# A change to a kernel

A Trainium2 kernel in raw Bass. Each change is traced through the code before it is run; then its result is given, and at the end why.

## The inputs

From the reference program:

~~~python
D_MODEL = 1024
BATCH = 1
SEQ = 256
DEPTH = 2
DEC_BATCH = 1
DEC_SEQ = 1024
PAST_LEN = 512
GRID_W = 64
HEAD_DIM = 64
NA_HEADS = 4
NA_KH = 8
NA_KW = 16
DIFF_HEADS = 4
DIFF_QK_DIM = 32
DIFF_V_DIM = 2 * DIFF_QK_DIM
FNET_GROUPS = 4
FNET_GROUP_DIM = 64
SWA_HEADS = 4
SWA_KV_HEADS = 2
SWA_WINDOW = 128
D_FF = 4 * D_MODEL
Q_BLOCK = 128
ROPE_BASE = 10000.0
NORM_EPS = 1e-6
NEG_INF = -1e30
NA_WIDTH = NA_HEADS * HEAD_DIM
DIFF_QK_WIDTH = DIFF_HEADS * 2 * DIFF_QK_DIM
DIFF_WIDTH = DIFF_HEADS * DIFF_V_DIM
FNET_WIDTH = FNET_GROUPS * FNET_GROUP_DIM
SWA_WIDTH = SWA_HEADS * HEAD_DIM
SWA_KV_WIDTH = SWA_KV_HEADS * HEAD_DIM
MIX_WIDTH = NA_WIDTH + DIFF_WIDTH + FNET_WIDTH + SWA_WIDTH
IN_WIDTH = 3 * NA_WIDTH + 2 * DIFF_QK_WIDTH + DIFF_WIDTH + FNET_WIDTH + SWA_WIDTH + 2 * SWA_KV_WIDTH
kernel_name = 'hybrid_diffusion_prefix_trunk_step'
~~~

The reference program's inputs, by name, type and shape:

~~~text
x_prompt: float32 [1, 256, 1024]
x_sample: float32 [1, 1024, 1024]
cache_na_k: float32 [1, 2, 512, 4, 64]
cache_na_v: float32 [1, 2, 512, 4, 64]
cache_diff_k: float32 [1, 2, 512, 4, 64]
cache_diff_v: float32 [1, 2, 512, 4, 64]
cache_swa_k: float32 [1, 2, 512, 2, 64]
cache_swa_v: float32 [1, 2, 512, 2, 64]
c: float32 [1, 1024]
c_ctx: float32 [1024]
w_ada: float32 [2, 1024, 6144]
b_ada: float32 [2, 6144]
norm1_g: float32 [2, 1024]
norm2_g: float32 [2, 1024]
w_in: float32 [2, 1024, 2304]
na_rpb: float32 [2, 4, 15, 31]
diff_lq1: float32 [2, 32]
diff_lk1: float32 [2, 32]
diff_lq2: float32 [2, 32]
diff_lk2: float32 [2, 32]
diff_subln_g: float32 [2, 64]
w_fourier: float32 [2, 256, 256]
swa_sink: float32 [2, 4]
w_out: float32 [2, 1024, 1024]
w_mlp1: float32 [2, 1024, 4096]
w_mlp2: float32 [2, 4096, 1024]
final_g: float32 [1024]
~~~

## The kernel

This version passes the check below. Parts that the changes do not touch are left out, as marked.

~~~python
import math
from collections import namedtuple
from contextlib import ExitStack
import numpy as np
import concourse.bass as bass
from concourse import mybir
F32 = mybir.dt.float32
F32R = mybir.dt.float32r
ALU = mybir.AluOpType
ACT = mybir.ActivationFunctionType
AX = mybir.AxisListType
P = 128
D = 1024
# ... lines 14 to 16 left out
TOK = LAT + SEQ
KEYS = LAT + PAST + SEQ
GRID_W, NA_KH, NA_KW = 64, 8, 16
# ... lines 20 to 26 left out
CHUNKS = [(0, 512), (512, 512), (1024, 256)]
NCH = len(CHUNKS)
# ... lines 29 to 35 left out
BR, BC = 2 * NA_KH - 1, 2 * NA_KW - 1
# ... lines 37 to 63 left out
    for kind, d in enumerate((32, HD)):
# ... lines 65 to 99 left out
    for v, (kind, h2, s) in enumerate((("B", 0, 0), ("B", 0, 1), ("B", 1, 0), ("B", 1, 1),
                                       ("A", 0, 0), ("D", 0, 0), ("A", 1, 0), ("D", 1, 0))):
# ... lines 102 to 150 left out
JOBS = attention_jobs()
NJ = len(JOBS)
# ... lines 153 to 155 left out
    return len(key_steps(JOBS[j][0], JOBS[j][3]))
PIECES = sum(n_pieces(j) for j in range(NJ))
STEPS = sum(n_steps(j) for j in range(NJ))
# ... lines 159 to 165 stand in the diff
    for j in range(NJ):
        n = n_steps(j)
        out += [(j, list(range(i, min(i + 2, n)))) for i in range(0, n, 2)]
    return out
SLOTS = slots()
NS = len(SLOTS)
FIRST_SLOT = [next(s for s in range(NS) if SLOTS[s][0] == j) for j in range(NJ)] + [NS]
SLOT_OF = {STEP0[j] + i: s for s, (j, steps) in enumerate(SLOTS) for i in steps}
def piece_slots():
    need = [0] * NS
    for j in range(NJ):
        for s in range(max(FIRST_SLOT[j] - PIECE_LEAD, 0), NS):
            need[s] = max(need[s], PIECE0[j + 1])
# ... lines 179 to 192 left out
ROW_AT = [max(FIRST_SLOT[j] - ROW_LEAD, -1) for j in range(NJ)]
assert all(MAXIMA_AT[j] < ROW_AT[j] or ROW_AT[j] < 0 for j in range(NJ)) and len(set(ROW_AT)) == NJ
TAKE_AT = [FIRST_SLOT[j + 1] + 1 for j in range(NJ)]
def third(s):
    return 2 * (s % 3)
# ... lines 198 to 200 left out
def piece_banks(g):
    s = next(s for s in range(NS) if g in SLOT_PIECES[s])
    first = (third(s + 1), 7)
    rest = (third(s - 1), third(s - 1) + 1)
    return first if g == SLOT_PIECES[s][0] else rest
def sum_groups():
    gs = []
    for j, (kind, _, _, c, _) in enumerate(JOBS):
        n = n_steps(j)
        g = 2 * SUM_SLOTS if kind == "B" and c < 2 else n
# ... lines 211 to 213 left out
NSUM = len(SUMS)
SUM_FIRST = {j: g for g, (j, i0, _) in enumerate(SUMS) if i0 == 0}
SUM_LAST = {j: g for g, (j, _, i1) in enumerate(SUMS) if i1 == n_steps(j)}
# ... lines 217 to 233 stand in the diff
    last, free = {}, {}
    for what, n, x, banks in order:
        free[what, n, x] = {last[b] for b in banks if b in last}
# ... lines 237 to 239 left out
def opens_sum(s):
    j, i0, _ = SUMS[SUM_OF[s]]
    return s == STEP0[j] + i0
# ... lines 243 to 245 left out
MORE = [g for g, (_, i0, _) in enumerate(SUMS) if i0]
# ... lines 247 to 253 left out
        form, kind, what = IN_UNITS[u]
        c0, n = CHUNKS[c]
# ... lines 256 to 271 left out
    for u, (form, kind, what) in enumerate(IN_UNITS):
# ... lines 273 to 364 left out
REST_DMAS = [{"B": 0, "A": 2, "D": 3}[JOBS[v * NCH][0]] + 3 * VALUES_FIRST[v] for v in range(NV)]
# ... lines 366 to 369 left out
PAIRS = [v for v in range(NV) if JOBS[v * NCH][0] != "B"]
NAO, NAO_RING = (len(PAIRS) + 2) * NCH - 3, 2
STORED_B = (len(PAIRS) - 1) * NCH
def ring_uses(l, idx):
    return (l * NAO + idx) // NAO_RING
def ring_slot(l, idx):
    return (l * NAO + idx) % NAO_RING
def ring_total(l, s, idx=NAO):
# ... lines 378 to 388 stand in the diff
B_STORED = [sum(1 for g in GROUPS if g.get("hi", -1) % 2 == b and 0 <= g.get("hi", -1) <=
                max(x["hi"] for x in GROUPS if "hi" in x and x["kind"] == "B")) for b in range(2)]
N_USES = [sum(1 for i in range(NN) if i % 2 == b) for b in range(2)]
# ... lines 392 to 394 left out
OUT_LAST = [2 * (NU_OUT * 2 + UNITS_AT[2].index(u) + 1) for u in range(NU_OUT)]
# ... lines 396 to 429 left out
def trunk(nc, I, O):
    ctx = ExitStack()
    ctx.enter_context(nc.allow_non_contiguous_dma(reason="small vectors are laid over the partitions"))
    def sem(name):
        return ctx.enter_context(nc.semaphore(name))
# ... lines 435 to 469 left out
    zero8 = put("zero8", [P, 8])
# ... lines 471 to 473 left out
    lam_s = put("lam_s", [P, 8])
    lam_i = put("lam_i", [P, 1])
    sub_g = put("sub_g", [P, 2])
    sink_c = put("sink_c", [P, 4])
# ... lines 478 to 511 left out
    mps, off = at("mps", [P, 2, 2, 4, 4], F32, MAX0)
# ... lines 513 to 585 left out
    o_b, off = at("o_b", [P, 2, TOK], F32, off)
    o_ad, off = at("o_ad", [P, TOK], F32, off)
# ... lines 588 to 604 left out
    rden = put("rden", [P, TOK])
    p_sink = put("p_sink", [P, 512])
    sn_t = [prob[x // 2][:, x % 2] for x in range(2 * NCH - 1)] + [p_sink]
    ao_hi = [put(f"ao_hi{i}", [P, 512], F32R) for i in range(NAO_RING)]
    ao_lo = [put(f"ao_lo{i}", [P, 512], F32R) for i in range(NAO_RING)]
# ... lines 610 to 652 left out
    a_init, a_tab, identr_rdy = sem("a_init"), sem("a_tab"), sem("identr_rdy")
# ... lines 654 to 659 left out
    s1_full, s1_max, m_col, m_rowp, m_rdy = sem("s1_full"), sem("s1_max"), sem("m_col"), sem("m_rowp"), [sem(f"m_rdy{i}") for i in range(3)]
    s2_full, s2_add, p_rdy, pv_done = sem("s2_full"), sem("s2_add"), sem("p_rdy"), sem("pv_done")
    sink_p, o_mul, o_free = sem("sink_p"), sem("o_mul"), sem("o_free")
    p_add, den_full, den_ev, den_more = sem("p_add"), sem("den_full"), sem("den_ev"), sem("den_more")
# ... lines 664 to 674 stand in the diff
                                                 sem("mlo_rdy"))
    y_full, y_ev, y_out = sem("y_full"), sem("y_ev"), sem("y_out")
    def pair_index(v, c):
        return PAIRS.index(v) * NCH + c if v < NV - 1 else NAO - NCH + c
    def settle(e):
        e.sem_inc(seen, 1)
    def barrier(e, k):
        settle(e)
        e.drain().then_inc(phase, 1)
        e.wait_ge(phase, 5 * k)
        settle(e)
# ... lines 686 to 689 left out
    def load_first(e, l, x):
        q, k = head_tiles(l, 0)[x]
        for row, pq, pk in ((0, 0, 0), (32, 1, 0), (64, 0, 1)):
            e.dma_start(q[row:row + 32].bitcast(F32), s_q["B"][pq, x * 64:x * 64 + 32]).then_inc(early_in[x], 16)
            e.dma_start(k[row:row + 32].bitcast(F32), s_k["B"][pk, x * 64:x * 64 + 32]).then_inc(early_in[x], 16)
        e.dma_start(k[96:97].bitcast(F32), ones_row(KEYS)).then_inc(early_in[x], 16)
    def load_head(e, l, v):
        kind, h2, half, _, _ = JOBS[v * NCH]
        b = v % 2
        if v >= 2:
            e.wait_ge(s2_full, l * STEPS + STEP0[(v - 1) * NCH])
        S, R = head_in[b], rest_in[b]
        if kind == "B":
            for x, (q, k) in enumerate(head_tiles(l, v)):
                r0 = (2 * h2 + x) * 64 + half * 32
                for row, pq, pk in ((32 * x, 0, 0), (32 - 32 * x, 1, 0), (64, 0, 1)):
                    e.dma_start(q[row:row + 32].bitcast(F32), s_q["B"][pq, r0:r0 + 32]).then_inc(S, 16)
                    e.dma_start(k[row:row + 32].bitcast(F32), s_k["B"][pk, r0:r0 + 32]).then_inc(S, 16)
# ... lines 708 to 710 left out
        for part, q, k, sm in ((0, q1[b], k1[b], S), (1, q2[b], k2[b], R)):
            e.dma_start(q.bitcast(F32), s_q[kind][part, h2 * P:(h2 + 1) * P]).then_inc(sm, 16)
            if kind == "A":
                e.dma_start(k.bitcast(F32), s_k["A"][part, h2 * P:(h2 + 1) * P]).then_inc(sm, 16)
            else:
                for x in range(2):
                    e.dma_start(k[x * 64:(x + 1) * 64].bitcast(F32), s_k["D"][part, h2 * 64:(h2 + 1) * 64]).then_inc(sm, 16)
    def load_bias(eng, l, h2, w):
        tab, sm = ((na_q, bq_in), (na_k, bk_in))[w]
        for x in range(2):
            for half, c0, r, n in BIAS_PARTS[w]:
                eng.dma_start(tab[half * 64:half * 64 + 64, x, c0:c0 + n * GRID_W],
                              s_toe[l, 2 * h2 + x, w, :, r * GRID_W:(r + n) * GRID_W]).then_inc(sm, 16)
    def load_values(e, l, v):
        kind, h2, _, _, _ = JOBS[v * NCH]
        S, w = rest_in[v % 2], VALUES_OF[v]
        if w >= 2:
            e.wait_ge(pv_done, l * STEPS + STEP0[(v - 1) * NCH])
        c0, n = {"A": (h2 * P, P), "B": (256 + h2 * P, P), "D": (896 + h2 * HD, HD)}[kind]
# ... lines 730 to 749 left out
    def hi_unit(pool, l, n, slot, prev):
# ... lines 751 to 754 left out
        pool.tensor_scalar(w_hi[slot], stage, 1.0, 0.0, ALU.mult, ALU.add).then_inc(whi_rdy, 1)
    def lo_unit(dve, l, n, slot):
        dve.wait_ge(whi_rdy, l * U_LAYER + n + 1)
        dve.tensor_tensor(w_lo[slot], stage, w_hi[slot].bitcast(F32), ALU.subtract).then_inc(wlo_rdy, 1)
# ... lines 759 to 780 left out
        c0, n = CHUNKS[c]
# ... lines 782 to 785 left out
        c0, n = CHUNKS[c]
# ... lines 787 to 792 left out
    def add_square(pool, nn, c, x):
# ... lines 794 to 799 left out
        pool.tensor_tensor(total, total, T.sq[x % 2][:, :n], ALU.add).then_inc(n_acc, 1)
# ... lines 801 to 813 left out
        c0, n = CHUNKS[c]
# ... lines 815 to 833 left out
        c0, n = CHUNKS[c]
# ... lines 835 to 845 left out
        c0, n = CHUNKS[c]
# ... lines 847 to 867 left out
    def _(sp):
# ... lines 869 to 894 left out
        for l in range(DEPTH):
# ... lines 896 to 915 left out
            def store(g):
# ... lines 917 to 935 left out
                if g["form"] != "n":
                    s = g["hi"] % 2
                    sp.wait_ge(zlo_rdy, l * NT + g["hi"] + 1)
                    what, kind, row = g["dst"]
# ... lines 940 to 952 left out
            for g in GROUPS:
                if g["i"] == U_GROUPS[1][5] or g["i"] - 2 in CACHE_AT[:-1]:
# ... lines 955 to 958 left out
                    sp.dma_start(cache_n, cache_src[b["kind"]][0, l].rearrange("(t p) h d -> p t (h d)", p=P)[
                        :, :, b["row"]:b["row"] + P]).then_inc(cache_in, 16)
# ... lines 961 to 1021 left out
            def denominators_out(j):
                c0, n = CHUNKS[JOBS[j][3]]
                v = JOBS[j][4]
                if SUM_LAST[j] in MORE:
                    sp.wait_ge(den_more, l * len(MORE) + MORE.index(SUM_LAST[j]) + 1)
# ... lines 1027 to 1036 left out
            def reciprocals(v):
# ... lines 1038 to 1040 left out
                if v:
                    sp.wait_ge(o_mul, l * NV + v)
# ... lines 1043 to 1045 left out
            def store_out(kind, h2, c):
# ... lines 1047 to 1049 left out
                r0 = {"A": 0, "B": 256, "D": 768}[kind] + h2 * P
                sp.wait_ge(ao_l, l * NAO + i + 1)
                for part, src in ((0, ao_hi[s]), (1, ao_lo[s])):
                    sp.dma_start(s_o[part, r0:r0 + P, c0:c0 + n], src[:, :n].bitcast(F32)).then_inc(ao_out[s], 16)
                stored[0] += 1
            sp.dma_start(swa_q, I["k_swa_mask_q"]).then_inc(a_tab, 16)
            sp.dma_start(swa_k, I["k_swa_mask_k"]).then_inc(a_tab, 16)
            sp.dma_start(sink_rows, I["k_sink_rows"].rearrange("s p n -> p s n")).then_inc(a_tab, 16)
            for x in range(2):
                sp.dma_start(sink_pair[64 * x:64 * x + 64], bass.AP(tensor=I["swa_sink"].tensor, offset=l * 4 + x,
                                                                    ap=[[0, 64], [2, 2]])).then_inc(a_tab, 16)
# ... lines 1061 to 1070 stand in the diff
                        load_values(sp, l, v + 1)
                if v == 1:
                    for tab in (na_q, na_k):
# ... lines 1074 to 1077 left out
                if kind == "D" and h2 == 0:
                    sp.wait_ge(s2_add, l * NADD + ADD0[v * NCH])
                    settle(sp)
                    load_bias(sp, l, 1, 1)
                if v == NV - 1:
                    sp.wait_ge(s1_max, l * 2 * PIECES + 2 * PIECE0[v * NCH])
                    settle(sp)
                    sp.wait_ge(s2_full, l * STEPS + STEP0[v * NCH])
                    settle(sp)
                    sp.wait_ge(s2_add, l * NADD + ADD0[v * NCH])
                    settle(sp)
                    sp.wait_ge(pv_done, l * STEPS + STEP0[v * NCH])
                    load_fourier()
                if v == 1:
                    sp.wait_ge(toe_in, (l + 1) * TOE_DMAS * 16)
                    settle(sp)
                    sp.wait_ge(b_init, (l + 1) * 8 * 16)
                    load_bias(sp, l, 0, 0)
                    load_bias(sp, l, 0, 1)
                if kind == "A" and h2 == 0:
                    load_fourier_early()
                denominators_out(v * NCH)
# ... lines 1100 to 1105 stand in the diff
            reciprocals(NV - 1)
            for s in range(NAO_RING):
                sp.wait_ge(ao_out[s], ring_total(l, s, STORED_B) * 32)
                settle(sp)
            sp.wait_ge(pv_done, (l + 1) * STEPS)
            settle(sp)
# ... lines 1112 to 1163 left out
    def _(pool):
        pool.sem_inc(mhi_rdy, CREDIT)
        pool.sem_inc(rp_2, CREDIT)
        for l in range(DEPTH):
# ... lines 1168 to 1171 left out
            def turned(g):
# ... lines 1173 to 1176 left out
                pool.tensor_tensor(rp2[r % 2], zf[r % 2], rope_t[r % 2][:, 0], ALU.mult).then_inc(rp_2, 1)
# ... lines 1178 to 1190 left out
                pool.wait_ge(a_init, l * 6 + 1 + x)
                pool.memset(sel_m[64 * x:64 * x + 1].bitcast(F32), 1.0).then_inc(a_init, 1)
            for i in range(3):
# ... lines 1194 to 1199 stand in the diff
                pool.wait_ge(rden_in, (l * NV + v + 1) * 32)
                if kind != "B":
                    done = sum(1 for p in PAIRS if p < v) * NCH
# ... lines 1203 to 1218 stand in the diff
                g = SUM_OF[s]
                total = acc[g % 2][:, :, q0:q0 + n]
                pool.wait_ge(p_rdy, l * STEPS + s + 1)
                if opens_sum(s - 1):
                    if g >= 2:
                        pool.wait_ge(den_full, l * NSUM + g - 1)
                    pool.tensor_tensor(total, prob[(s - 1) % NP_RING][:, :, :n], prob[s % NP_RING][:, :, :n], ALU.add
                                       ).then_inc(p_add, 1)
                else:
# ... lines 1228 to 1237 stand in the diff
            pool.wait_ge(o_dl, (l + 1) * 3)
            for u in range(NU_OUT):
                if u == 1:
                    for s in range(NAO_RING):
                        pool.wait_ge(ao_out[s], ring_total(l, s) * 32)
                        settle(pool)
# ... lines 1244 to 1298 left out
    def _(act):
# ... lines 1300 to 1304 left out
        def expand(l, h, r, strip):
            row = BR * GRID_W
# ... lines 1307 to 1330 left out
        for l in range(DEPTH):
# ... lines 1332 to 1396 left out
            act.wait_ge(lam_d, l * 5 + 2)
            act.activation(lam_s[:, 2:4], lam_s[:, 0:2], ACT.Exp).then_inc(lam_e, 1)
            def max_row(j):
                act.wait_ge(m_rowp, l * NJ + j + 1)
                if j > 3:
                    act.wait_ge(m_rdy[j % 3], l * LAYER_ROWS[j % 3] + M_ROWS[j - 3])
                act.activation(row_sb[j % 3], bank[0:8, ROW_BANK[j], 0:P], ACT.Copy, scale=-1.0).then_inc(row_ev, 1)
            def send_row(j):
                kind, _, _, c, v = JOBS[j]
                c0, n = CHUNKS[c]
                act.wait_ge(row_ev, l * (NJ - 1) + j)
                for x, (q, _) in enumerate(head_tiles(l, v)):
                    out = q[96:97, c0:c0 + n] if kind == "B" else m_neg[j % 3][64 * x:64 * x + 1, :n]
                    act.dma_start(out.bitcast(F32).rearrange("a (t p) -> a t p", p=P),
                                  row_sb[j % 3][4 * x:4 * x + n // P].bitcast(F32)).then_inc(m_rdy[j % 3], 16)
            def exponentials(j, i):
# ... lines 1413 to 1427 left out
                act.activation(out, src, ACT.Exp, scale=FS if kind == "B" else 1.0).then_inc(p_rdy, 1)
            def sink_row(j):
                _, h2, _, c, v = JOBS[j]
                n = CHUNKS[c][1]
                x = D_JOBS.index(j)
                if x:
                    act.wait_ge(den_full, l * NSUM + SUM_LAST[D_JOBS[x - 1]] + 1)
                else:
                    act.wait_ge(a_tab, (l + 1) * A_TAB)
# ... lines 1437 to 1439 left out
            def upper_out(idx, src, n):
                s = ring_slot(l, idx)
                if ring_uses(l, idx):
                    act.wait_ge(ao_out[s], ring_uses(l, idx) * 32)
                act.activation(ao_hi[s][:, :n], src, ACT.Copy).then_inc(ao_h, 1)
            def upper_pair(v, c):
                c0, n = CHUNKS[c]
                act.wait_ge(o_mul, l * NV + v + 1)
                if v == NV - 1 and c == 0:
                    act.activation(h_hi[:, KT - 1, c0:c0 + n], o_ad[:, c0:c0 + n], ACT.Copy).then_inc(o_dh, 1)
                    return
                upper_out(pair_index(v, c), o_ad[:, c0:c0 + n], n)
            def take(j):
                c0, n = CHUNKS[JOBS[j][3]]
                v = JOBS[j][4]
                act.wait_ge(pv_done, l * STEPS + STEP0[j + 1])
                if v >= 2:
                    act.wait_ge(o_mul, l * NV + v - 1)
# ... lines 1458 to 1487 left out
            def reciprocals_in(v):
                act.wait_ge(rden_out, l * NV * 16 + (v + 1) * 16)
                if v:
                    act.wait_ge(o_mul, l * NV + v)
                for x in range(2):
                    act.dma_start(rden[64 * x:64 * x + 64], bass.AP(tensor=s_rden.tensor, offset=(2 * v + x) * TOK,
                                                                    ap=[[0, 64], [1, TOK]])).then_inc(rden_in, 16)
            for s in range(NS + SUM_LAG + 1):
                if s in TAKE_AT:
                    take(TAKE_AT.index(s))
                if s in DEN_AT:
                    j = DEN_AT.index(s)
# ... lines 1500 to 1511 stand in the diff
                    denominators_in(DEN_IN_AT[s])
                if s in RDEN_OUT_AT:
                    reciprocals_out(RDEN_OUT_AT[s])
                if s in RDEN_IN_AT:
                    reciprocals_in(RDEN_IN_AT[s])
                if s in PAIR_AT:
                    upper_pair(*PAIR_AT[s])
            act.wait_ge(p_add, (l + 1) * NADDED)
            settle(act)
            for x in range(2 * NCH):
# ... lines 1522 to 1527 stand in the diff
                act.wait_ge(sn_full, l * 6 + x + 1)
                act.activation(sn_t[x][:, :n], bank[:, x % 2, :n], ACT.Sqrt, bias=eps_c, scale=1.0 / HD).then_inc(sn_std, 1)
# ... lines 1530 to 1590 left out
            def row(i):
# ... lines 1592 to 1619 left out
    def _(dve):
# ... lines 1621 to 1637 left out
        dve.tensor_scalar(cond_t[:, 1], cond_t[:, 0], 1.0, None, ALU.add).then_inc(cond_d, 1)
# ... lines 1639 to 1641 left out
        dve.tensor_tensor(cond, cond, cond_t[:, 2], ALU.mult).then_inc(cond_d, 1)
# ... lines 1643 to 1652 left out
        for l in range(DEPTH):
            def scales(l, w):
                for cd in range(2):
                    g0 = 8 * (3 * w + 1)
                    dve.scalar_tensor_tensor(out=mod_a[:, w, :, cd], in0=mods[l][:, g0:g0 + KT, cd], scalar=1.0,
                                             in1=gains[:, w], op0=ALU.add, op1=ALU.mult).then_inc(mod_rdy, 1)
            def next_modulation(j0, j1):
                for cd in range(2):
                    dve.tensor_tensor(mods[1][:, j0:j1, cd], bank[:, 7, 0:96].rearrange("p (j c) -> p j c", c=2)[:, j0:j1, cd],
                                      b_col[:, j0:j1], ALU.add).then_inc(nx_mods, 1)
            def next_mods(b, cd, k):
# ... lines 1664 to 1668 left out
                if k:
                    dve.wait_ge(nx_mac, x)
                    dve.scalar_tensor_tensor(out=nx_acc[:, cd], in0=nx_w[:, k], scalar=cond[:, k, cd:cd + 1],
                                             in1=nx_acc[:, cd], op0=ALU.mult, op1=ALU.add).then_inc(nx_mac, 1)
# ... lines 1673 to 1679 left out
            def lambdas():
                dve.tensor_tensor_reduce(rp1[:, 0:32], lam_v[:, 0], lam_v[:, 1], 1.0, 0.0, ALU.mult, ALU.add,
                                         lam_s[:, 0:1]).then_inc(lam_d, 1)
                dve.tensor_tensor_reduce(rp1[:, 32:64], lam_v[:, 2], lam_v[:, 3], 1.0, 0.0, ALU.mult, ALU.add,
                                         lam_s[:, 1:2]).then_inc(lam_d, 1)
            def lower(g, src, scale):
# ... lines 1686 to 1688 left out
                dve.scalar_tensor_tensor(out=z_lo[s][:, :n], in0=src[:, :n], scalar=scale, in1=z_hi[s][:, :n].bitcast(F32),
                                         op0=ALU.mult, op1=ALU.subtract).then_inc(zlo_rdy, 1)
            def evacuate(g):
                if g["form"] in ("t", "cache"):
                    lower(g, bank[:, g["i"] % 4], g.get("scale", 1.0))
                if g["i"] and GROUPS[g["i"] - 1]["form"] == "rope":
# ... lines 1695 to 1698 left out
                    dve.tensor_tensor(rp1, bank[:, 4 + r % 2], rope_t[r % 2][:, 1], ALU.mult).then_inc(rp_1, 1)
                    dve.wait_ge(rp_1, l * NR + r + 1 + CREDIT)
                    dve.wait_ge(rp_2, l * NR + r + 1 + CREDIT)
                    dve.tensor_tensor(zr[0], rp1, rp2[r % 2], ALU.add).then_inc(zr_rdy, 1)
# ... lines 1703 to 1711 left out
            def early_maxima(i, where):
                for j, p, x in EARLY_AT.get((i, where), ()):
                    n = EARLY.index((j, p, x))
                    t, y = row_pieces("B", JOBS[j][3])[p][:2]
                    dve.wait_ge(s1_full, l * 2 * PIECES + n + 1)
                    dve.tensor_reduce(mp[j % 2][:, x, t, y + 1:y + 2], bank[:, 6 + n % 2], AX.X, ALU.max).then_inc(s1_max, 1)
# ... lines 1718 to 1740 left out
            dve.wait_ge(s1_max, l * 2 * PIECES + len(EARLY))
            dve.tensor_reduce(mcol[0], mp[0][:, :, :, 1:4], AX.X, ALU.max).then_inc(m_col, 1)
            barrier(dve, l * PHASES + 1)
            def table_ready(sm, h2):
                dve.wait_ge(sm, (l * 2 + h2 + 1) * 2 * 16 * len(BIAS_PARTS[0]))
            def piece(j, p):
                kind, h2, _, c, v = JOBS[j]
                t, y, _, n, tab = row_pieces(kind, c)[p]
                g0 = PIECE0[j] + p
                if p == 0 and j >= 2:
                    dve.wait_ge(m_col, l * NJ + j - 1)
                if tab is not None and kind == "A":
                    table_ready(bq_in, h2)
                for x in range(2):
                    dve.wait_ge(s1_full, l * 2 * PIECES + 2 * g0 + x + 1)
                    src = bank[:, piece_banks(g0)[x], :n]
                    if tab is None:
                        dve.tensor_reduce(mp[j % 2][:, x, t, y + 1:y + 2], src, AX.X, ALU.max).then_inc(s1_max, 1)
                    else:
                        table = na_q[:, x, tab:tab + n] if kind == "A" else swa_q[:, tab:tab + n]
                        dve.tensor_tensor_reduce(src, src, table, 1.0, 3.0 * NEG, ALU.add, ALU.max,
                                                 mp[j % 2][:, x, t, y + 1:y + 2]).then_inc(s1_max, 1)
# ... lines 1763 to 1768 stand in the diff
                    most = dve.tensor_reduce(mcol[j % 2][:, :, t0:t1], mp[j % 2][:, :, t0:t1, (0 if kind == "D" else 1):np_ + 1], AX.X, ALU.max)
                most.then_inc(m_col, 1)
            def add_bias(j, i):
                kind, h2, _, c, _ = JOBS[j]
                _, q0, n, tab = key_steps(kind, c)[i]
                si = STEP0[j] + i
                b, out = step_bank(si), prob[si % NP_RING]
                if kind == "A":
                    table_ready(bk_in, h2)
                dve.wait_ge(pv_done, l * STEPS + si - NP_RING + 1)
                dve.wait_ge(p_add, l * NADDED + ADDED[si - NP_RING])
                settle(dve)
                dve.wait_ge(s2_full, l * STEPS + si + 1)
                if kind == "D":
                    for x in range(2):
                        add = dve.tensor_tensor(out[:, x, :n], bank[:, b + x, :n], swa_k[:, tab:tab + n], ALU.add)
                else:
                    for o, w, col in bias_segments(c, tab, q0, n):
                        add = dve.tensor_tensor(out[:, :, o:o + w], bank[:, b:b + 2, o:o + w], na_k[:, :, col:col + w], ALU.add)
                add.then_inc(s2_add, 1)
            def invert(v):
                dve.wait_ge(den_in, l * NV * 16 + (v + 1) * 16)
                if v:
                    dve.wait_ge(rden_out, l * NV * 16 + v * 16)
                if JOBS[v * NCH][2] == 0:
# ... lines 1794 to 1799 stand in the diff
                dve.wait_ge(ao_h, l * NAO + idx + 1)
                s = ring_slot(l, idx)
                dve.tensor_tensor(ao_lo[s][:, :n], src, ao_hi[s][:, :n].bitcast(F32), ALU.subtract).then_inc(ao_l, 1)
            def lower_direct(i, k, src, n):
                dve.wait_ge(o_dh, l * 3 + i + 1)
                dve.tensor_tensor(h_lo[:, k, 0:n], src, h_hi[:, k, 0:n].bitcast(F32), ALU.subtract).then_inc(o_dl, 1)
            def lower_pair(v, c):
                c0, n = CHUNKS[c]
                if v == NV - 1 and c == 0:
                    lower_direct(2, KT - 1, o_ad[:, c0:c0 + n], n)
                    return
                lower_out(pair_index(v, c), o_ad[:, c0:c0 + n], n)
            def more_sum(m):
                g = MORE[m]
                j = SUMS[g][0]
                n = CHUNKS[JOBS[j][3]][1]
                dve.wait_ge(den_full, l * NSUM + g + 1)
                dve.wait_ge(den_ev, l * NJ + j + 1)
# ... lines 1818 to 1846 stand in the diff
                    for i in steps:
                        if (j, i) in ADD_INDEX:
                            add_bias(j, i)
                    piece_at(s, 1)
# ... lines 1851 to 1863 stand in the diff
                dve.tensor_tensor(fc_e[:, t], fc_n[:, t], rev, ALU.add).then_inc(f_fold, 1)
                dve.tensor_tensor(fc_r[:, t], fc_n[:, t], rev, ALU.subtract).then_inc(f_fold, 1)
            for m in range(2):
# ... lines 1867 to 1872 stand in the diff
                dve.wait_ge(sn_std, l * 6 + x + 1)
                if x == 2:
                    invert(NV - 1)
                dve.reciprocal(prob[-1][:, x % 2, :n], sn_t[x][:, :n]).then_inc(sn_r, 1)
                dve.wait_ge(sn_r, l * 6 + x + 1)
                dve.scalar_tensor_tensor(out=sn_t[x][:, :n], in0=o_b[:, h2, c0:c0 + n], scalar=sub_g[:, 1:2],
                                         in1=prob[-1][:, x % 2, :n], op0=ALU.mult, op1=ALU.mult).then_inc(sn_o, 1)
# ... lines 1880 to 1885 left out
            def lower_fourier(c):
                c0, n = CHUNKS[c]
                for m in range(2):
                    dve.wait_ge(f_hi, (l * NCH + c) * 2 + m + 1)
                    dve.tensor_tensor(h_lo[:, 4 + m, c0:c0 + n], bank[:, (0 if c == 1 else 6) + m, :n],
                                      h_hi[:, 4 + m, c0:c0 + n].bitcast(F32), ALU.subtract).then_inc(f_lo, 1)
# ... lines 1892 to 1895 left out
            def residual(l, gate, q, bk, k, c):
# ... lines 1897 to 1900 left out
                dve.scalar_tensor_tensor(out=x, in0=bank[:, bk, :n], scalar=mods[l][:, gate + k, cd:cd + 1], in1=x,
                                         op0=ALU.mult, op1=ALU.add).then_inc(q_free, 1)
# ... lines 1903 to 1930 left out
            def hidden(b, bb, c):
                n = CHUNKS[c][1]
                buf = (bb * 3 + c) % 2
                for m in range(2):
# ... lines 1935 to 1938 left out
                    dve.tensor_tensor(m_f[m][:, :n], m_r[m][:, :n], m_r[m][:, :n], ALU.mult).then_inc(sqr_rdy, 1)
                for m in range(2):
                    x = b * 6 + (c * 2 + m)
                    dve.wait_ge(mhi_rdy, l * M_LAYER + x + 1 + CREDIT)
                    dve.tensor_tensor(m_lo[buf][:, m, :n], m_f[m][:, :n], m_hi[buf][:, m, :n].bitcast(F32),
                                      ALU.subtract).then_inc(mlo_rdy, 1)
# ... lines 1945 to 2011 left out
    def _(pe):
# ... lines 2013 to 2067 left out
        for l in range(DEPTH):
# ... lines 2069 to 2162 left out
            pe.wait_ge(m_col, l * NJ + 1)
# ... lines 2164 to 2186 left out
            def free(what, x=0):
                for form, n, y in sorted(FREE[what + (x,)]):
                    if form == "piece":
                        pe.wait_ge(s1_max, l * 2 * PIECES + 2 * n + y + 1)
                    elif form == "row":
                        pe.wait_ge(row_ev, l * (NJ - 1) + n)
                    elif form == "den":
                        if n in MORE:
                            pe.wait_ge(den_more, l * len(MORE) + MORE.index(n) + 1)
# ... lines 2196 to 2201 left out
            def max_row(j):
                pe.wait_ge(m_col, l * NJ + j + 1)
                free(("row", j))
                pe.matmul(bank[0:8, ROW_BANK[j], 0:P], mcol[j % 2].rearrange("p x t -> p (x t)"), ident_r, start=True, stop=True
                          ).then_inc(m_rowp, 1)
            def scores(j, i):
                kind, _, _, c, v = JOBS[j]
                key0, q0, n, _ = key_steps(kind, c)[i]
                si, b = STEP0[j] + i, v % 2
                if i == 0:
                    if j:
                        pe.wait_ge(m_rdy[j % 3], l * LAYER_ROWS[j % 3] + M_ROWS[j])
                    else:
                        pe.wait_ge(row0_rdy, (l + 1) * 2)
                    if kind != "B":
                        pe.wait_ge(rest_in[b], l * REST_ALL[b] + REST_IN[v])
                        pe.wait_ge(a_init, (l + 1) * 6)
                    settle(pe)
                qs = slice(CHUNKS[c][0] + q0, CHUNKS[c][0] + q0 + n)
                ks = slice(key0, key0 + P)
                s0 = step_bank(si)
                out = [bank[:, s0 + x, :n] for x in range(2)]
                free(("step", si))
                if kind == "B":
                    for x in range(2):
                        q, k = head_tiles(l, v)[x]
                        mm = pe.matmul(out[x], k[0:97, ks], q[0:97, qs], start=True, stop=True)
                    mm.then_inc(s2_full, 1)
                    return
                for y, (k, q) in enumerate(((k1[b], q1[b]), (k1[b], q2[b]), (k2[b], q1[b]))):
                    for x in range(2):
                        rows = slice(64 * x, 64 * x + 64)
                        pe.matmul(out[x], k[rows, ks], q[rows, qs], start=(y == 0), stop=False)
                for x in range(2):
                    rows = slice(64 * x, 64 * x + 64)
                    mm = pe.matmul(out[x], sel_m[rows], m_neg[j % 3][rows, q0:q0 + n], start=False, stop=True)
                mm.then_inc(s2_full, 1)
            def values(j, i):
                kind, _, _, c, v = JOBS[j]
                steps = key_steps(kind, c)
# ... lines 2242 to 2253 left out
            def sums(g):
# ... lines 2255 to 2257 left out
                pe.wait_ge(p_add, l * NADDED + ADDED[STEP0[j] + i1 - 1])
                free(("den", g))
                if sink:
                    pe.wait_ge(sink_p, l * len(D_JOBS) + D_JOBS.index(j) + 1)
# ... lines 2262 to 2267 left out
            def fold():
                pe.wait_ge(s1_max, (l + 1) * 2 * PIECES)
                settle(pe)
# ... lines 2271 to 2277 left out
                mm.then_inc(f_gp, 1)
            for s in range(NS + SUM_LAG):
                if s < NS:
# ... lines 2281 to 2290 stand in the diff
                if s == NS + SUM_LAG - 1:
                    fold()
                if s in SUM_AT:
                    sums(SUM_AT.index(s))
                if s < NS:
# ... lines 2296 to 2374 left out
            def row(i):
# ... lines 2376 to 2459 left out
~~~

## The check

Each version is built for the chip and then run in the instruction-level simulator with its race detector on. The run must end, and the outputs must be finite and agree with the reference within bounds. A version can fail by a data race, a semaphore race, a deadlock, NaN or inf, wrong values, a read of memory that it has not written, or a refusal by the build. The simulator fills memory that was never written with NaN and refuses most reads of bytes that still belong to an earlier tile.

## Change 1, to the kernel above

~~~diff
--- before.py
+++ after.py
@@ -159,7 +159,7 @@
 PIECE0 = [sum(n_pieces(i) for i in range(j)) for j in range(NJ + 1)]
 STEP0 = [sum(n_steps(i) for i in range(j)) for j in range(NJ + 1)]
 NV = NJ // NCH
-ROW_LEAD, PIECE_LEAD, HEAD_LEAD = 2, 4, 4
+ROW_LEAD, PIECE_LEAD, HEAD_LEAD = 2, 3, 4
 SUM_SLOTS, SUM_LAG = 3, 2
 def slots():
     out = []
@@ -217,17 +217,17 @@
 SUM_AT = [SLOT_OF[STEP0[j] + i1 - 1] + SUM_LAG for j, _, i1 in SUMS]
 SUM_OF = {STEP0[j] + i: g for g, (j, i0, i1) in enumerate(SUMS) for i in range(i0, i1)}
 assert len(set(SUM_AT)) == NSUM
-ROW_BANK = [third(s + 1) + 1 for s in ROW_AT]
+ROW_BANK = [7] * NJ
 DEN_BANK = [7 if g == NSUM - 1 else third(SUM_AT[g] + 2) + 1 for g in range(NSUM)]
 def bank_users():
     order = []
     for s in range(NS + SUM_LAG):
         if s < NS:
             order += [("piece", g, x, (piece_banks(g)[x],)) for g in SLOT_PIECES[s][:2] for x in range(2)]
-            order += [("row", j, 0, (ROW_BANK[j],)) for j in range(NJ) if ROW_AT[j] == s]
             for i in SLOTS[s][1]:
                 si = STEP0[SLOTS[s][0]] + i
                 order.append(("step", si, 0, (step_bank(si), step_bank(si) + 1)))
+            order += [("row", j, 0, (ROW_BANK[j],)) for j in range(NJ) if ROW_AT[j] == s]
         order += [("den", g, 0, (DEN_BANK[g],)) for g in range(NSUM) if SUM_AT[g] == s]
         if s < NS:
             order += [("piece", g, x, (piece_banks(g)[x],)) for g in SLOT_PIECES[s][2:] for x in range(2)]
@@ -378,11 +378,13 @@
     return sum(1 for g in range(l * NAO + idx) if g % NAO_RING == s)
 PAIR_OUT_AT = {FIRST_SLOT[(v + 1) * NCH] + 2: v for v in range(NV - 1)}
 DEN_IN_AT = {FIRST_SLOT[(v + 1) * NCH] + 3: v for v in range(NV - 1)}
-RECIP_AT = {FIRST_SLOT[(v + 1) * NCH] + 4: v for v in range(NV - 1)}
-RDEN_OUT_AT = {FIRST_SLOT[(v + 1) * NCH] + 5: v for v in range(NV - 1)}
-RDEN_IN_AT = {FIRST_SLOT[(v + 1) * NCH] + 6: v for v in range(NV - 1)}
-SCALE_AT = {FIRST_SLOT[(v + 1) * NCH] + 8: v for v in range(NV - 1)}
-PAIR_AT = {FIRST_SLOT[(v + 1) * NCH] + 9 + c: (v, c) for v in PAIRS if v < NV - 1 for c in range(NCH)}
+RECIP_AT = {FIRST_SLOT[(v + 1) * NCH] + 4 + (v < NV - 2): v for v in range(NV - 1)}
+RDEN_OUT_AT = {FIRST_SLOT[(v + 1) * NCH] + 5 + (v < NV - 2): v for v in range(NV - 1)}
+RDEN_IN_AT = {FIRST_SLOT[(v + 1) * NCH] + 6 + (v < NV - 2): v for v in range(NV - 1)}
+SCALE_AT = {FIRST_SLOT[(v + 1) * NCH] + 8 + (v < NV - 2): v for v in range(NV - 1)}
+PAIR_AT = {FIRST_SLOT[(v + 1) * NCH] + 9 + (v < NV - 2) + c: (v, c) for v in PAIRS if v < NV - 1 for c in range(NCH)}
+HALF_PAIRS = [v for v in range(NV) if JOBS[v * NCH][0] == "B" and JOBS[v * NCH][2]]
+HALVES_AT = {FIRST_SLOT[(4 + i) * NCH] + 2: v for i, v in enumerate(HALF_PAIRS)}
 A_TAB = 7 * 16
 D_JOBS = [j for j in range(NJ) if JOBS[j][0] == "D"]
 T_USES = [sum(1 for i in range(NT) if i % 2 == b) for b in range(2)]
@@ -664,11 +666,11 @@
     den_out = [sem(f"den_out{i}") for i in range(2)]
     den_in, den_rdy, rden_out, rden_in = sem("den_in"), sem("den_rdy"), sem("rden_out"), sem("rden_in")
     o_dh, o_dl = sem("o_dh"), sem("o_dl")
-    ao_h, ao_l, o_diff = sem("ao_h"), sem("ao_l"), sem("o_diff")
+    ao_h, ao_l, o_sum = sem("ao_h"), sem("ao_l"), sem("o_sum")
     ao_out = [sem(f"ao_out{i}") for i in range(NAO_RING)]
     den_inv = sem("den_inv")
     sn_sq, sn_full, sn_std, sn_r, sn_o = sem("sn_sq"), sem("sn_full"), sem("sn_std"), sem("sn_r"), sem("sn_o")
-    lam_d, lam_e = sem("lam_d"), sem("lam_e")
+    lam_d, lam_e, sink_cols = sem("lam_d"), sem("lam_e"), sem("sink_cols")
     o_in = [sem(f"o_in{i}") for i in range(NCH)]
     q_full, q_free = sem("q_full"), sem("q_free")
     p1_full, r_rdy, sqr_rdy, mhi_rdy, mlo_rdy = (sem("p1_full"), sem("r_rdy"), sem("sqr_rdy"), sem("mhi_rdy"),
@@ -1061,10 +1063,6 @@
             load_head(sp, l, 1)
             for v in range(NV):
                 kind, h2 = JOBS[v * NCH][:2]
-                if kind == "D" and h2 == 0:
-                    sp.wait_ge(s1_max, l * 2 * PIECES + 2 * PIECE0[v * NCH])
-                    settle(sp)
-                    load_bias(sp, l, 1, 0)
                 if v and v + 1 < NV:
                     load_head(sp, l, v + 1)
                     if VALUES_FIRST[v + 1]:
@@ -1100,6 +1098,10 @@
                 if v - 1 in PAIRS:
                     for cc in range(NCH):
                         store_out(JOBS[(v - 1) * NCH][0], JOBS[(v - 1) * NCH][1], cc)
+                if kind == "A" and h2 == 0:
+                    sp.wait_ge(s1_max, l * 2 * PIECES + 2 * PIECE0[(v + 1) * NCH])
+                    settle(sp)
+                    load_bias(sp, l, 1, 0)
                 denominators_out(v * NCH + 1)
             denominators_out(NJ - 1)
             denominators_in(NV - 1)
@@ -1194,6 +1196,24 @@
                 pool.wait_ge(a_init, l * 6 + 3 + i)
                 pool.memset(m_neg[i].bitcast(F32), -1.0e30).then_inc(a_init, 1)
             pool.wait_ge(a_init, l * 6 + 6)
+            def sinks(h2):
+                for x in range(2):
+                    put_in = pool.tensor_scalar(mps[:, :, x, :, 0], zero8.rearrange("p (i t) -> p i t", i=2),
+                                                sink_c[:, 2 * h2 + x:2 * h2 + x + 1], None, ALU.add)
+                put_in.then_inc(sink_cols, 1)
+            pool.wait_ge(lam_e, l + 1)
+            pool.tensor_tensor(lam_s[:, 4:5], lam_s[:, 3:4], lam_s[:, 2:3], ALU.subtract).then_inc(lam_d, 1)
+            pool.tensor_scalar(lam_s[:, 6:7], lam_i, -1.0, 1.0, ALU.mult, ALU.add).then_inc(lam_d, 1)
+            pool.wait_ge(lam_d, l * 5 + 4)
+            pool.tensor_tensor(lam_s[:, 5:6], lam_s[:, 4:5], lam_i, ALU.subtract)
+            pool.tensor_tensor(sub_g[:, 1:2], sub_g[:, 0:1], lam_s[:, 6:7], ALU.mult).then_inc(lam_d, 1)
+            sinks(0)
+            def lower_pair(v, c):
+                c0, n = CHUNKS[c]
+                idx = pair_index(v, c)
+                ring = ring_slot(l, idx)
+                pool.wait_ge(ao_h, l * NAO + idx + 1)
+                pool.tensor_tensor(ao_lo[ring][:, :n], o_ad[:, c0:c0 + n], ao_hi[ring][:, :n].bitcast(F32), ALU.subtract).then_inc(ao_l, 1)
             def scale(v):
                 kind, h2, half, _, _ = JOBS[v * NCH]
                 raw = o_raw[v % 2]
@@ -1203,16 +1223,21 @@
                     if done:
                         pool.wait_ge(ao_h, l * NAO + done)
                         pool.wait_ge(ao_l, l * NAO + done)
+                    pool.wait_ge(o_sum, (l + 1) * 2)
                     settle(pool)
                     pool.tensor_tensor(o_ad, raw, rden, ALU.mult).then_inc(o_mul, 1)
                 elif half == 0:
                     pool.tensor_tensor(o_b[:, h2], raw, rden, ALU.mult).then_inc(o_mul, 1)
                 else:
                     pool.wait_ge(o_mul, l * NV + v)
+                    if h2:
+                        pool.wait_ge(o_sum, l * 2 + h2)
                     settle(pool)
-                    pool.tensor_tensor(raw, raw, rden, ALU.mult).then_inc(o_diff, 1)
-                    pool.wait_ge(o_diff, l * 2 + h2 + 1)
-                    pool.tensor_tensor(o_b[:, h2], o_b[:, h2], raw, ALU.add).then_inc(o_mul, 1)
+                    pool.tensor_tensor(o_ad, raw, rden, ALU.mult).then_inc(o_mul, 1)
+            def halves(v):
+                h2 = JOBS[v * NCH][1]
+                pool.wait_ge(o_mul, l * NV + v + 1)
+                pool.tensor_tensor(o_b[:, h2], o_b[:, h2], o_ad, ALU.add).then_inc(o_sum, 1)
             def add_step(s):
                 j, i = STEP_JOB[s]
                 _, q0, n, _ = key_steps(JOBS[j][0], JOBS[j][3])[i]
@@ -1228,10 +1253,20 @@
                     pool.wait_ge(p_add, l * NADDED + ADDED[s] - 1)
                     pool.tensor_tensor(total, total, prob[s % NP_RING][:, :, :n], ALU.add).then_inc(p_add, 1)
             for s in range(STEPS):
+                if SLOT_OF[s] - 1 in PAIR_AT and s == STEP0[SLOTS[SLOT_OF[s]][0]] + SLOTS[SLOT_OF[s]][1][0]:
+                    lower_pair(*PAIR_AT[SLOT_OF[s] - 1])
+                if s == STEP0[D_JOBS[2] + 1]:
+                    pool.wait_ge(m_col, l * NJ + D_JOBS[2] + 1)
+                    sinks(1)
+                if SLOT_OF[s] in HALVES_AT and s == STEP0[SLOTS[SLOT_OF[s]][0]] + SLOTS[SLOT_OF[s]][1][0]:
+                    halves(HALVES_AT[SLOT_OF[s]])
                 if SLOT_OF[s] in SCALE_AT and s == STEP0[SLOTS[SLOT_OF[s]][0]] + SLOTS[SLOT_OF[s]][1][0]:
                     scale(SCALE_AT[SLOT_OF[s]])
                 if not opens_sum(s):
                     add_step(s)
+            for s in sorted(PAIR_AT):
+                if s >= NS - 1:
+                    lower_pair(*PAIR_AT[s])
             scale(NV - 1)
             pool.wait_ge(sn_o, l * 6 + 6)
             pool.wait_ge(ao_l, (l + 1) * NAO)
@@ -1500,12 +1535,13 @@
                     take_sum(j)
                     if j + 1 in D_JOBS:
                         sink_row(j + 1)
-                if s in ROW_AT:
-                    max_row(ROW_AT.index(s))
-                    send_row(ROW_AT.index(s))
                 if s < NS:
                     for i in SLOTS[s][1]:
                         exponentials(SLOTS[s][0], i)
+                        if s in ROW_AT and i == SLOTS[s][1][0]:
+                            max_row(ROW_AT.index(s))
+                if s in ROW_AT:
+                    send_row(ROW_AT.index(s))
                 if s in PAIR_OUT_AT:
                     pair_denominators_out(PAIR_OUT_AT[s])
                 if s in DEN_IN_AT:
@@ -1522,6 +1558,7 @@
                 c, h2 = divmod(x, 2)
                 c0, n = CHUNKS[c]
                 act.wait_ge(pv_done, (l + 1) * STEPS)
+                act.wait_ge(o_sum, (l + 1) * 2)
                 act.activation(sn_t[x][:, :n], o_b[:, h2, c0:c0 + n], ACT.Square).then_inc(sn_sq, 1)
             for x in range(2 * NCH):
                 n = CHUNKS[x // 2][1]
@@ -1763,6 +1800,8 @@
             def maxima(j):
                 kind, _, _, c, _ = JOBS[j]
                 dve.wait_ge(s1_max, l * 2 * PIECES + 2 * PIECE0[j + 1])
+                if kind == "D":
+                    dve.wait_ge(sink_cols, l * 2 + JOBS[j][1] + 1)
                 if j >= 2:
                     dve.wait_ge(m_rowp, l * NJ + j - 1)
                 for t0, t1, np_ in tile_runs(kind, c):
@@ -1794,6 +1833,7 @@
                     dve.reciprocal(den_r, den_c).then_inc(den_rdy, 1)
                 else:
                     dve.reciprocal(den_1, den_c).then_inc(den_inv, 1)
+                    dve.wait_ge(lam_d, l * 5 + 5)
                     dve.wait_ge(den_inv, l * 2 + JOBS[v * NCH][1] + 1)
                     dve.tensor_scalar(den_r, den_1, lam_s[:, 5:6], None, ALU.mult).then_inc(den_rdy, 1)
             def lower_out(idx, src, n):
@@ -1818,29 +1858,13 @@
                 if g - 1 in MORE:
                     dve.wait_ge(den_more, l * len(MORE) + m)
                 dve.tensor_tensor(den_sb[j % 2][:, :n], den_sb[j % 2][:, :n], bank[:, DEN_BANK[g], :n], ALU.add).then_inc(den_more, 1)
-            def sinks(h2):
-                for x in range(2):
-                    dve.tensor_scalar(mps[:, :, x, :, 0], zero8.rearrange("p (i t) -> p i t", i=2), sink_c[:, 2 * h2 + x:2 * h2 + x + 1],
-                                      None, ALU.add)
-            def lambda_now():
-                dve.wait_ge(lam_e, l + 1)
-                dve.wait_ge(a_tab, (l + 1) * A_TAB)
-                dve.tensor_tensor(lam_s[:, 4:5], lam_s[:, 3:4], lam_s[:, 2:3], ALU.subtract).then_inc(lam_d, 1)
-                dve.tensor_scalar(lam_s[:, 6:7], lam_i, -1.0, 1.0, ALU.mult, ALU.add).then_inc(lam_d, 1)
-                dve.wait_ge(lam_d, l * 5 + 4)
-                dve.tensor_tensor(lam_s[:, 5:6], lam_s[:, 4:5], lam_i, ALU.subtract)
-                dve.tensor_tensor(sub_g[:, 1:2], sub_g[:, 0:1], lam_s[:, 6:7], ALU.mult).then_inc(lam_d, 1)
-                dve.wait_ge(lam_d, l * 5 + 5)
             def piece_at(s, x):
                 if x < len(SLOT_PIECES[s]):
                     g = SLOT_PIECES[s][x]
                     piece(*PIECE_JOB[g])
                     if g + 1 in PIECE0:
                         maxima(PIECE_JOB[g][0])
-                    if g + 1 == PIECE0[D_JOBS[2] + 1]:
-                        dve.wait_ge(m_col, l * NJ + D_JOBS[2] + 1)
-                        sinks(1)
-            for s in range(NS + 1):
+            for s in range(NS):
                 if s < NS:
                     j, steps = SLOTS[s]
                     piece_at(s, 0)
@@ -1851,13 +1875,8 @@
                     if s in MORE_AT:
                         more_sum(MORE_AT.index(s))
                     piece_at(s, 2)
-                if s == 6:
-                    lambda_now()
-                    sinks(0)
                 if s in RECIP_AT:
                     invert(RECIP_AT[s])
-                if s in PAIR_AT:
-                    lower_pair(*PAIR_AT[s])
             for t in range(FKT):
                 rev = bank[:, 2 + t // 2, (1 - t % 2) * 256:(2 - t % 2) * 256]
                 dve.wait_ge(f_flip, l * 2 + 2)
@@ -1867,6 +1886,8 @@
                 dve.wait_ge(f_gp, l + 1)
                 dve.tensor_copy(g_cs[:, m], bank[:, m].rearrange("p (s n) -> p s n", s=2)).then_inc(f_g, 1)
                 dve.tensor_scalar(g_neg[:, m], bank[:, m, 256:512], -1.0, None, ALU.mult).then_inc(f_g, 1)
+            dve.wait_ge(ao_l, l * NAO + (len(PAIRS) - 1) * NCH)
+            dve.wait_ge(lam_d, l * 5 + 5)
             for x in range(2 * NCH):
                 c, h2 = divmod(x, 2)
                 c0, n = CHUNKS[c]
@@ -2281,10 +2302,10 @@
                     j, steps = SLOTS[s]
                     for g in SLOT_PIECES[s][:2]:
                         piece(*PIECE_JOB[g])
+                    for i in steps:
+                        scores(j, i)
                     if s in ROW_AT:
                         max_row(ROW_AT.index(s))
-                    for i in steps:
-                        scores(j, i)
                 if 1 <= s <= NS:
                     for i in SLOTS[s - 1][1]:
                         values(SLOTS[s - 1][0], i)
~~~

### Trace

1. Hunks in order.
- PIECE_LEAD goes 4 to 3. ROW_BANK becomes 7 everywhere, and "row" moves behind "step" in `bank_users`.
- RECIP, RDEN, SCALE and PAIR slots shift by one for v < NV-2. HALVES_AT is new.
- Semaphores: `o_diff` becomes `o_sum`; `sink_cols` is new.
- SP: `load_bias(sp, l, 1, 0)` moves from the top of v=5 to inside v=4.
- Pool: gains `sinks`, the lambda arithmetic on lam_s and sub_g, `lower_pair` and `halves`. The half==1 scale now writes `o_ad`.
- ACT: `max_row` goes after the slot's first exponential, `send_row` after both, and Square waits `o_sum`.
- DVE: `maxima` waits `sink_cols`, `invert` waits `lam_d`. `sinks`, `lambda_now` and the in-loop `lower_pair` go; two waits are added before the sn loop.
- PE: `max_row` goes after `scores`.

2. Does bank 7 for every row collide? PE's `max_row` calls `free(("row", j))`, and its issue order is now pieces, scores, row. `bank_users` lists the same order. The next slot's first piece takes (third(s+1), 7), and the "row" form makes PE wait on `row_ev`. ACT reads `ROW_BANK[j]` behind `m_rowp` and raises `row_ev` on that activation. The last den group also uses bank 7 and is in the same order list. The bank is covered by its bookkeeping.

3. Can the row order deadlock? In slot s PE issues the scores and then the row. ACT takes the first exponential (needs the scores), the row (needs `m_rowp`), then the second exponential. PE waits `m_rdy` only at i == 0 of job j, ROW_LEAD=2 slots after its row, while `send_row` is still in the row's own slot. With PIECE_LEAD 3, the maxima fall at least a slot before the row. The printed assert `MAXIMA_AT[j] < ROW_AT[j]` checks that; MAXIMA_AT's own lines are left out. No cycle appears.

4. Halves. The job kinds give v = B,B,B,B,A,D,A,D, so HALF_PAIRS = [1, 3] and HALVES_AT = {FIRST_SLOT[12]+2: 1, FIRST_SLOT[15]+2: 3}. Pool order: scale(1) at FIRST_SLOT[6]+9 writes o_ad; halves(1) at FIRST_SLOT[12]+2 waits o_mul >= 2 and raises o_sum to 1. scale(3) at FIRST_SLOT[12]+9 waits o_sum >= 1, and halves(3) at FIRST_SLOT[15]+2 raises it to 2. scale(4) at FIRST_SLOT[15]+9 waits o_sum >= 2 before rewriting o_ad. Layer 1 adds 2. ACT's Square waits (l+1)*2. All reads and writes of o_ad and o_b here are ordered.

5. `lower_pair` on Pool. PAIR_AT slot s is lowered at the first step of slot s+1, after the `ao_h` wait. Slots up to NS-2 are met in the loop and the tail takes `s >= NS - 1`, so each is met once. Operands o_ad, ao_hi and ao_lo are SBUF, legal for GpSimd. With the ring of two, ACT's third upper waits `ao_out`, which needs Pool's first `ao_l`; Pool gives that a slot earlier. DVE's later use of `ao_l` has the added wait (len(PAIRS)-1)*3 = 9. This holds.

6. SP's moved bias load. It rewrites na_q after `s1_max` reaches 2*PIECE0[15], so after every A h2=0 maximum has been read. It delays denominators_out(13) until those pieces are done. The pieces need only job 14's predecessors, and the den_sb parity buffer of job 13 is wanted again by job 15. No cycle is seen.

7. Lambda counts. DVE raises lam_d by 2, ACT waits 2 and raises lam_e, Pool adds two and waits l*5+4, then adds one for 5. The lam_s[:,5:6] write carries no increment; the sub_g instruction behind it does. The Trainium skill's GPSIMD Engine Reference says that completion needs all eight cores, each taking instructions in turn, so sub_g's completion covers it. `invert` for half 1 and the sn loop both wait 5. Counts agree.

8. sink_cols: Pool raises it once at the start and once at step STEP0[18], behind m_col >= 18, which is past maxima(17). `maxima(15)` wants 1 and `maxima(21)` wants 2. The mps column 0 is ordered for its DVE readers.

9. Which waits left with `lambda_now`? It held `dve.wait_ge(lam_e, l + 1)` and `dve.wait_ge(a_tab, (l + 1) * A_TAB)`. The first moved to Pool. The second appears in no added line. What does a_tab guard? SP issues swa_q, swa_k, sink_rows and two sink_pair DMAs on it, 5 of its 7; the other two are in lines left out.

10. Who reads those bytes on DVE? For D jobs `piece` runs `tensor_tensor_reduce(src, src, table...)` with `table = swa_q[...]`. Only kind A calls `table_ready`; for D the waits are `m_col` and `s1_full`. `add_bias` adds `swa_k[:, tab:tab + n]` behind `pv_done`, `p_add` and `s2_full`. Formerly the a_tab wait at s == 6 stood ahead of every D job (j=15 on). Now DVE's code from `barrier(dve, l * PHASES + 1)` to the sn loop, printed in full, waits on a_tab nowhere.

11. Is there a transitive order? The printed a_tab wait is ACT's, in `sink_row` for the first D job, called in the slot where job 14's sum is taken. That sum comes SUM_LAG=2 slots after job 14's last step, while job 15's pieces end 3 slots before FIRST_SLOT[15]. So DVE's first swa_q reads come ahead of it. None of PE's printed waits on s1_max, m_col, m_rdy, row_ev, rest_in and a_init names a_tab. Pool's added code waits lam_e, lam_d, m_col, o_mul, o_sum and ao_h, none of which carries a_tab. SP issues later DMAs on the same queue, whose semaphores DVE reaches. The skill's "DMA: Bandwidth & Descriptors" says that completion is not FIFO per issuing engine, so a later DMA's semaphore need not order an earlier one's write. Some Pool, ACT and SP lines are left out and could hold an a_tab wait; none is printed.

12. Pool's own reads: `sinks(0)` reads sink_c, and the lambda lines read lam_i and sub_g right after lam_e, early in the phase. In the code before, the same operands stood behind a_tab as well. Their DMAs are in lines left out, so whether they ride on a_tab is not settled; if so, this may be a second and earlier race of the same kind.

13. Weighing. Banks, rings, halves, row order and counts close. The dropped a_tab wait leaves the DMA write of swa_q unordered with DVE's read in job 15's first masked piece, and possibly Pool's reads before it. The table has probably landed by then in time, so values would be right, but a race detector looks for order, not luck. The forecast is a data race; the left-out lines are the main doubt.

Verdict before the run: it fails with a data race (chance of passing: 21 in 100).

### Result

The version passed the check.

## Why change 1 passed

A near version read memory that it had not written, or went out of bounds:

~~~text
RuntimeError: Attempt to read data for sbuf tensor ao_hi0_208 (id: 165) accessed memory that's potentially conflicting with
  - cache_n_104 (line 447, 
~~~

From that version to this one:

~~~diff
--- before.py
+++ after.py
@@ -1212,5 +1212,5 @@
                 c0, n = CHUNKS[c]
                 idx = pair_index(v, c)
-                ring = idx % NAO_RING
+                ring = ring_slot(l, idx)
                 pool.wait_ge(ao_h, l * NAO + idx + 1)
                 pool.tensor_tensor(ao_lo[ring][:, :n], o_ad[:, c0:c0 + n], ao_hi[ring][:, :n].bitcast(F32), ALU.subtract).then_inc(ao_l, 1)
~~~

The place where the near version broke is the ring index in the new Pool `lower_pair`. ACT's `upper_out` writes `ao_hi[s]` with `s = ring_slot(l, idx)`, which is `(l * NAO + idx) % NAO_RING`. PAIRS is [4, 5, 6, 7], so NAO = (4 + 2) * 3 - 3 = 15, an odd number over a ring of 2. In layer 0 `idx % NAO_RING` gives the same slot. In layer 1 it gives the other: for idx 0 ACT writes `ao_hi[15 % 2]`, that is `ao_hi[1]`, while the near version would read `ao_hi[0]`.

The near version's message names exactly a read of `ao_hi0` over bytes potentially conflicting with `cache_n`. The layer and idx are not in the message; layer 1, idx 0 is likely, as those bytes had by then served `cache_n` and ACT had not refilled slot 0. The line `ring = ring_slot(l, idx)` makes Pool read what ACT wrote, behind `pool.wait_ge(ao_h, l * NAO + idx + 1)`, and puts `ao_lo` in the slot that SP's `store_out` stores.

The rule that a read must not touch another tile's bytes is the checker's; the slot arithmetic is the code's. The calls before each slot's first step, and the tail loop, reach all nine entries of PAIR_AT once per layer.

On a chip. No chip run of this version is shown, and a pass in the simulator leaves that open.

The trace in hindsight. Steps 11 and 13 went wrong; step 10 reads the printed code correctly, and step 12 states only a condition. Step 11 admits that "Some Pool, ACT and SP lines are left out and could hold an a_tab wait", yet step 13 makes "The dropped a_tab wait" the forecast. The passing version does lack that DVE wait, but the run reported no race. The second suspicion, on `sinks(0)` and the lambda operands, is unproved as well. Step 11 was right that the printed `sink_row` wait comes too late for job 15's first pieces. It was wrong to state that none of the semaphores in Pool's added code carries a_tab: an increment also carries what its engine waited for before it, and ACT waits on a_tab in `sink_row` before it first raises `ao_h`. What it assumed was that the semaphore of a later DMA on SP's queue, such as the `bq_in` that DVE waits for in `table_ready`, did not order the DVE read.

Step 5 passed over the real risk. It speaks of "the ring of two" and the `ao_out` wait but never computes the slot in layer 1. The printed `NAO` and `ring_slot` give 15 and a parity flip, which is what shows that the new line must carry `l`.

To carry over. When a ring consumer moves to another engine, compute its slot and the producer's for the first index of every layer, since an odd number of uses per layer flips the parity of a two-slot ring. A removed wait is not proved missing while any engine's possible earlier wait, drain or barrier is out of view.
